# A change to a kernel

A Trainium2 kernel in raw Bass. Each change is traced through the code before it is run; then its result is given, and at the end why.

## The inputs

From the reference program:

~~~python
D_MODEL = 1024
BATCH = 1
SEQ = 512
DEPTH = 1
HGRN_HEADS = 8
HGRN_DK = 128
HGRN_DV = 128
HGRN_WIDTH = HGRN_HEADS * HGRN_DK
HGRN_CHUNK = 64
CONV_CH = D_MODEL // 2
CONV_WIDTH = 31
N_EXPERTS = 16
N_GROUPS = 4
EXPERTS_PER_GROUP = N_EXPERTS // N_GROUPS
TOP_K = 2
EXPERT_FF = 512
IN_COLS = 4 * HGRN_WIDTH + 2 * CONV_CH + 2 * D_MODEL
EPS = 1e-6
kernel_name = "hgrn2_conformer_gated_moe_adaln"
_drawn_inputs = setup_inputs
def setup_inputs(seed: int = 0) -> dict:
    key = jax.random.key(seed)
    ks = jax.random.split(key, 24)
    f32 = jnp.float32
    def nrm(k, shape, scale):
        return jax.random.normal(k, shape, f32) * scale
    H_DV = HGRN_HEADS * HGRN_DV
    return {
        "x": nrm(ks[0], (BATCH, SEQ, D_MODEL), 1.0),
        "c": nrm(ks[1], (BATCH, D_MODEL), 1.0),
        "w_ada": nrm(ks[2], (DEPTH, D_MODEL, 6 * D_MODEL), 0.5 * D_MODEL ** -0.5),
        "b_ada": nrm(ks[3], (DEPTH, 6 * D_MODEL), 0.02),
        "norm_mix_g": 1.0 + nrm(ks[4], (DEPTH, D_MODEL), 0.02),
        "w_in": nrm(ks[5], (DEPTH, D_MODEL, IN_COLS), D_MODEL ** -0.5),
        "hgrn_lb_logits": nrm(ks[6], (DEPTH, HGRN_WIDTH), 0.5),
        "hgrn_onorm_g": 1.0 + nrm(ks[7], (DEPTH, HGRN_HEADS, HGRN_DV), 0.02),
        "w_o_hgrn": nrm(ks[8], (DEPTH, H_DV, D_MODEL), H_DV ** -0.5),
        "conv_w": nrm(ks[9], (DEPTH, CONV_WIDTH, CONV_CH), CONV_WIDTH ** -0.5),
        "conv_b": nrm(ks[10], (DEPTH, CONV_CH), 0.02),
        "conv_ln_g": 1.0 + nrm(ks[11], (DEPTH, CONV_CH), 0.02),
        "conv_ln_b": nrm(ks[12], (DEPTH, CONV_CH), 0.02),
        "w_o_conv": nrm(ks[13], (DEPTH, CONV_CH, D_MODEL), CONV_CH ** -0.5),
        "w_out": nrm(ks[14], (DEPTH, D_MODEL, D_MODEL), D_MODEL ** -0.5),
        "norm_ffn_g": 1.0 + nrm(ks[15], (DEPTH, D_MODEL), 0.02),
        "w_router": nrm(ks[16], (D_MODEL, N_EXPERTS), D_MODEL ** -0.5),
        "router_bias": nrm(ks[17], (N_EXPERTS,), 0.01),
        "w_gate_e": nrm(ks[18], (DEPTH, N_EXPERTS, D_MODEL, EXPERT_FF), D_MODEL ** -0.5),
        "w_up_e": nrm(ks[19], (DEPTH, N_EXPERTS, D_MODEL, EXPERT_FF), D_MODEL ** -0.5),
        "w_down_e": nrm(ks[20], (DEPTH, N_EXPERTS, EXPERT_FF, D_MODEL), EXPERT_FF ** -0.5),
        "final_norm_g": 1.0 + nrm(ks[21], (D_MODEL,), 0.02),
    }
def setup_inputs(seed=0):
    import zlib
    import numpy as np
    out = dict(_drawn_inputs(seed))
    spreads = {}
    factors = {'norm_mix_g': 4.899,
     'hgrn_onorm_g': 22.958,
     'conv_b': 34.136,
     'conv_ln_g': 51.424,
     'conv_ln_b': 64.0,
     'final_norm_g': 7.608,
     'norm_ffn_g': 8.0,
     'router_bias': 8.0}
    for name, (base, spread) in spreads.items():
        noise = np.random.default_rng([zlib.crc32(name.encode()), seed]).standard_normal(out[name].shape)
        drawn = base * np.exp(spread * noise) if base else spread * noise
        out[name] = __import__('jax').numpy.asarray(drawn.astype(out[name].dtype))
    for name, factor in factors.items():
        out[name] = (out[name] * factor).astype(out[name].dtype)
    return out
~~~

## The kernel

This version passes the check below. Parts that the changes do not touch are left out, as marked.

~~~python
from contextlib import ExitStack
import concourse.bass as bass
from concourse import mybir
import numpy as np
F32 = mybir.dt.float32
F32R = mybir.dt.float32r
I32 = mybir.dt.int32
ACT = mybir.ActivationFunctionType
ALU = mybir.AluOpType
AX = mybir.AxisListType
P = 128
T = 512
D = 1024
KT = D // P
# ... lines 15 to 19 left out
CT = CC // P
CW = 31
PADW = CW - 1
NE = 16
FF = 512
EPS = 1e-6
CHW = 256
# ... lines 27 to 35 stand in the diff
FG = FF // GT
NPAIR = 2 * T
PADIDX = 1 << 14
# ... lines 39 to 41 left out
C_ALL = C_WR + KT * NE
K_ID, K_ONE, K_MD, K_MC, K_MV, K_TRI, K_IO = 0, 128, 256, 384, 512, 640, 768
K_W4, K_VAL = K_IO + P, K_IO + P + 4
K_ALL = K_VAL + 2 * TT
def plan():
# ... lines 47 to 54 left out
    for n, (kind, i) in enumerate(chunks):
# ... lines 56 to 58 left out
def trunk_kernel(nc, xT, x, cols, consts, masks, w_ada, b_ada_row, w_in, w_o_hgrn, w_o_conv,
                 w_out, router_bias, g_ffn, g_final, w_gate, w_up, w_down, h2_dram, y_dram,
# ... lines 61 to 63 left out
    for s, (kind, tile, _, _) in enumerate(steps):
        at_step[(kind, tile)] = s
    tmp_no = {}
    for s, (kind, tile, _, _) in enumerate(steps):
# ... lines 68 to 72 left out
    with ctx:
        base = (nc.sbuf_base + 63) // 64 * 64
        top = [base]
        placed = {}
# ... lines 77 to 80 left out
        def at(name, where, shape, dt=F32, plus=0):
            return nc.alloc_sbuf_tensor_at(name, shape, dt, offset=placed[where] + plus)
# ... lines 83 to 115 left out
        xsq = at("xsq", "CS", [P, KT, T])
        ada_r = at("ada_r", "UACC", [P, 4, T], F32, 4 * CT * (T + PADW))
        ada_w = [at(f"ada_w{i}", r, [P, 4, T]) for i, r in
                 enumerate(("F", "K", "Q", "V", "TOT", "OG", "DG", "ST"))]
        cact32 = at("cact32", "TMP", [P, KT, 32])
        on_hi = [at("on0_hi", "ON0", [P, QH, T], F32R), at("on1_hi", "Q", [P, QH, T], F32R)]
        on_lo = [at("on0_lo", "ON0", [P, QH, T], F32R, 8192), at("on1_lo", "V", [P, QH, T], F32R)]
        mb_t = [at("mb0", "F", [P, 4, T]), at("mb1", "K", [P, 4, T])]
        m_hi = at("m_hi", "CS", [P, KT, T], F32R)
        m_lo = at("m_lo", "TOT", [P, KT, T], F32R)
        ada_acc = at("ada_acc", "UACC", [P, 4, D])
        ada_p = [at("ada_p0", "DG", [P, 4, T]), at("ada_p1", "ST", [P, 4, T])]
        rows = at("rows", "ON0", [P, 4, D])
        x2_t = at("x2_t", "Q", [P, TT, D])
        h2_t = at("h2_t", "F", [P, TT, D])
        h2T = at("h2T", "TOT", [P, KT, T])
# ... lines 132 to 134 left out
        mask_t = at("mask_t", "MASK", [P, NLEV * 64], I32)
        tmp = at("tmp", "TMP", [P, 2, T])
        rst = at("rst", "RST", [P, T])
        sc_T = at("sc_T", "RST", [NE, T])
        mod1 = at("mod1", "SMALL", [P, 16])
        cact = at("cact", "SMALL", [P, 8], F32, 64)
        lbc = at("lbc", "SMALL", [P, 32], F32, 96)
        eps_c = at("eps_c", "SMALL", [P, 1], F32, 224)
# ... lines 143 to 169 stand in the diff
               at("fin2", "HT", [P, 2, D], F32, 16384), at("fin3", "HT", [P, 2, D], F32, 24576)]
        fsq = at("fsq", "ST", [P, D])
        fsq2 = at("fsq2", "ST", [P, D], F32, 4096)
        rt = at("rt", "ON0", [P, 32, TT * NE])
        slot1 = at("slot1", "ON0", [P, 2 * TT, P], F32, 8192)
        job1 = at("job1", "MASK", [P, 2 * TT, NPOS])
        proj = ctx.enter_context(nc.psum_tensor("proj", [P, 2, 512], F32))
        pp = ctx.enter_context(nc.psum_tensor("pp", [P, 1024], F32))
        ha = ctx.enter_context(nc.psum_tensor("ha", [P, 4, 512], F32))
        ident = con_t[:, K_ID:K_ID + P]
# ... lines 180 to 184 left out
        sem = lambda name: ctx.enter_context(nc.semaphore(name))
# ... lines 186 to 271 left out
        s_oj = sem("jobs_one_hot")
        s_ix = sem("index_table_done")
        s_ig = sem("gather_indices_done")
# ... lines 275 to 285 stand in the diff
        s_lf = sem("first_halves_lo_done")
        s_as = sem("ada_columns_summed")
        s_ad = sem("act_transposed")
        s_at = sem("act_copied")
        s_dn = sem("down_done")
# ... lines 291 to 297 stand in the diff
        s_f2 = sem("final_second_added")
        s_fr = sem("final_root_inverted")
        s_fo = sem("final_done")
# ... lines 301 to 305 left out
        def bank_of(s):
            return ha[:, s - 2, :] if s in (2, 3) else proj[:, s % 2, :]
        def tile_ready(eng, s):
            eng.wait_ge(s_tile, s + 1)
        last_step = {n: s for s, (_, _, n, _) in enumerate(steps)}
# ... lines 311 to 319 left out
        for qd in range(2):
# ... lines 321 to 323 left out
            for n, x_ in enumerate(("x1", "x2", "x3", "x4", "x5")):
# ... lines 325 to 342 left out
        assert total_taps == CW * CT
# ... lines 344 to 346 left out
        assert len(ADA_AT) == 16, len(ADA_AT)
# ... lines 348 to 359 left out
            w = w_o_hgrn if kind == "ya" else w_out
            return w[0].rearrange("(k p) n -> p k n", p=P)[:, :, CHW * i:CHW * (i + 1)]
        def chunk_view(ap, n):
            return ap[:, n % 2, :].rearrange("p (k n) -> p k n", k=4 if chunks[n][0] == "yb" else 8)
        def expert_view(s, c):
            return ew[s][c][:, :].rearrange("p (k n) -> p k n", k=2 if c >= 4 else 4)
        def expert_load(eng, e, s, c, part_=None):
            w, kk = (w_gate, 4) if c < 2 else (w_up, 4) if c < 4 else (w_down, 2)
# ... lines 368 to 374 stand in the diff
        NCH = len(chunks)
        @block.sync
        def _(sp):
# ... lines 378 to 396 left out
            for n in range(NCH):
# ... lines 398 to 403 left out
                if chunks[n] == ("wo", 1):
                    sp.wait_ge(s_ml, KT)
                    sp.dma_start(gffn[:, :], g_ffn.broadcast_to([P, D])).then_inc(s_gf, 16)
# ... lines 407 to 433 stand in the diff
            sp.wait_ge(s_jb, 1)
            e2 = sp.value_load(jobs_i[0:1, 2 * MAXR:2 * MAXR + 1], min_val=0, max_val=NE - 1)
            with sp.If(e2 == 1):
                for c in range(6):
                    expert_load(sp, e2, 2, c, 16)
            with sp.Else():
                for c in range(6):
                    expert_load(sp, e2, 2, c)
            last = last_round(sp)
# ... lines 443 to 458 stand in the diff
                sp.wait_ge(s_fo, tt + 1)
                sp.dma_start(out[P * tt:P * (tt + 1), :], fin[tt][:, 0, :]).then_inc(s_out, 16)
            sp.wait_ge(s_out, 16 * TT)
        @block.tensor
        def _(pe):
            def mm3(outap, a_hi, a_lo, b_hi, b_lo, first, last):
                pe.matmul(outap, a_hi, b_hi, start=first, stop=False)
                pe.matmul(outap, a_hi, b_lo, start=False, stop=False)
                return pe.matmul(outap, a_lo, b_hi, start=False, stop=last)
            pe.wait_ge(s_par, 16 * 2)
            def ada_rows(b, h):
                pe.wait_ge(s_ada[2 * b + h], 16)
                for j in range(4):
                    mm = pe.matmul(ha[32 * j:32 * j + 32, b, :], cact32[:, 4 * h + j, :], ada_w[2 * b + h][:, j, :],
# ... lines 473 to 475 left out
            def ada_columns(b):
# ... lines 477 to 481 left out
                for c in range(4):
                    q = 512 * (b % 2) + P * c
                    mm = pe.transpose(pp[:, q:q + P], ada_r[:, b, P * c:P * c + P], ident)
# ... lines 485 to 495 left out
            pe.matmul(pp[:, 0:T], mean_d, xsq[:, 0, :], start=True, stop=True).then_inc(s_p0, 1)
# ... lines 497 to 615 left out
            for s, (kind, tile, n, t) in enumerate(steps):
# ... lines 617 to 632 left out
                else:
                    kk = CT if kind == "yb" else KT
# ... lines 635 to 668 left out
            def logits(tt):
                pe.wait_ge(s_h2c, tt + 1)
                for k in range(KT):
                    mm = pe.matmul(pp[0:NE, P * tt:P * tt + P], cols_t[:, C_WR + NE * k:C_WR + NE * k + NE],
                                   h2T[:, k, P * tt:P * tt + P], start=(k == 0), stop=(k == KT - 1))
# ... lines 674 to 683 left out
            for tt in range(TT):
                mm = pe.transpose(pp[:, 512 + NE * tt:512 + NE * tt + NE], sc_T[:, P * tt:P * tt + P], ident[0:NE, 0:NE])
# ... lines 686 to 688 left out
            pe.matmul(pp[:, 576:640], tri, chosen, start=True, stop=False)
            for t2 in range(TT - 1):
                for tt in range(t2 + 1, TT):
                    pe.matmul(pp[:, 576 + NE * tt:576 + NE * tt + NE], ones, chosen[:, NE * t2:NE * t2 + NE],
                              start=False, stop=(t2 == TT - 2))
            pe.matmul(pp[:, 640:704], ones, chosen, start=True, stop=True).then_inc(s_rk, 1)
            pe.wait_ge(s_oh1, 2 * TT)
            pe.wait_ge(s_oj, 1)
# ... lines 697 to 768 stand in the diff
            eng.wait_ge(s_raw[n % 2], 16 * (n // 2 + 1))
        @block.scalar
        def _(act):
            act.wait_ge(s_par, 16 * 2)
            act.activation(cact[:, :], cols_t[:, C_C:C_C + 8], ACT.Sigmoid).then_inc(s_cs, 1)
            for k in range(KT):
# ... lines 775 to 787 left out
            def ada_out(b):
                act.wait_ge(s_ao, b + 1)
                act.activation(ada_r[:, b, :], ha[:, b, :], ACT.Copy).then_inc(s_ac, 1)
# ... lines 791 to 794 left out
            def half_hi(n, half):
                raw_ready(act, n)
                part_ = slice(1024 * half, 1024 * half + 1024)
                act.activation(w_hi[:, n, part_], w_raw[:, n, part_], ACT.Copy).then_inc(s_hi if half else s_hf, 1)
            load_table(ACT.Sqrt, 0)
            act.wait_ge(s_p0, 1)
            act.activation(rst[:, :], pp[:, 0:T], ACT.Sqrt, bias=eps_c[:, 0:1]).then_inc(s_sq0, 1)
# ... lines 802 to 879 left out
            def item(what):
                if what[0] == "x1":
                    act.wait_ge(s_x1, what[1] + 1)
                    act.activation(kd_t[:, :, :].rearrange("p a b -> p (a b)"),
                                   ha[:, 0:3, :].rearrange("p a b -> p (a b)"), ACT.Copy).then_inc(s_kd, 1)
                elif what[0] == "x3":
                    act.wait_ge(s_x3, what[1] + 1)
                    act.activation(o_t[:, :, :], ha[:, :, :], ACT.Copy).then_inc(s_oc, 1)
                    act.activation(osq[:, :, :], ha[:, :, :], ACT.Square).then_inc(s_oc, 1)
                elif what[0] == "x4":
                    act.wait_ge(s_x4, what[1] + 1)
                    act.activation(osq[:, 0, :], ha[:, 0, :], ACT.Sqrt, scale=1024.0, bias=eps32[:, 0:1]).then_inc(s_rt, 1)
# ... lines 892 to 894 left out
                elif what == ("ln", 1):
                    act.wait_ge(s_l1, 2)
                    act.wait_ge(s_hl, KT)
                    act.activation(rst[:, :], pp[:, 512:1024], ACT.Sqrt, bias=eps_c[:, 0:1]).then_inc(s_la, 1)
# ... lines 899 to 910 left out
                elif what[0] == "row":
                    act.wait_ge(s_ar, what[1] + 1)
                    act.activation(rows[:, 2 * what[1]:2 * what[1] + 2, :].rearrange("p a (b n) -> p (a b) n", b=2),
                                   ha[:, :, :], ACT.Copy).then_inc(s_rw, 1)
            for s, (kind, tile, n, t) in enumerate(steps):
# ... lines 916 to 930 left out
            def h2T_copy(tt):
                act.wait_ge(s_h2p, tt + 1)
                act.activation(h2T[:, :, P * tt:P * tt + P],
                               ha[:, 2 * (tt % 2):2 * (tt % 2) + 2, :].rearrange("p a (k n) -> p (a k) n", n=P),
# ... lines 935 to 939 left out
            act.wait_ge(s_n2, 1)
            act.dma_start(gfin[:, :], g_final.broadcast_to([P, D])).then_inc(s_gl, 16)
# ... lines 942 to 966 stand in the diff
                act.wait_ge(s_f2, tt + 1)
                if tt:
# ... lines 969 to 974 left out
        def _(dve):
# ... lines 976 to 978 left out
            for i in range(GT):
                dve.memset(part[JS * i:JS * i + JS, :], float(i - GT)).then_inc(s_pt, 1)
# ... lines 981 to 992 left out
            dve.tensor_copy(cact32[:, :, :], cact[:, :].rearrange("p (k o) -> p k o", o=1).broadcast_to([P, KT, 32])).then_inc(s_c32, 1)
# ... lines 994 to 1035 left out
            def half_lo(n, half):
                dve.wait_ge(s_hi if half else s_hf, n + 1)
                raw_ready(dve, n)
                part_ = slice(1024 * half, 1024 * half + 1024)
# ... lines 1040 to 1053 left out
            def evacuate(s, kind, tile, n, t):
# ... lines 1055 to 1106 left out
                elif kind == "wo":
# ... lines 1108 to 1114 left out
                    r2 = rst[:, :].rearrange("p (a n) -> p a n", a=2)
                    dve.tensor_tensor(r2, bank.rearrange("p (a n) -> p a n", a=2),
                                      rows[:, 0:1, c0:c0 + CHW].broadcast_to([P, 2, CHW]), ALU.mult).then_inc(free, 1)
                    evacuated(dve, s)
                    xs = x2_t[:, 2 * t:2 * t + 2, c0:c0 + CHW]
                    dve.tensor_tensor(xs, xs, r2, ALU.add).then_inc(s_x2d, 1)
                    if tile == 3:
# ... lines 1122 to 1126 left out
                        dve.wait_ge(s_mp, KT)
# ... lines 1128 to 1135 left out
            def conv(upto):
                while conv_at[0] < min(upto, CW * CT):
                    i = conv_at[0]
                    w, ct = i // CT, i % CT
                    src = u_t[:, ct, w:w + T]
# ... lines 1141 to 1150 left out
            def item(what):
# ... lines 1152 to 1159 left out
                elif what[0] == "lev":
# ... lines 1161 to 1164 left out
                    dst = st_t[:, :, :].rearrange("p u (b two m) -> p u b two m", two=2, m=m)[:, :, :, 1, :]
# ... lines 1166 to 1168 left out
                    dve.copy_predicated(dst, msk.broadcast_to([P, NUNIT, 64 // m, m]),
                                        pp[:, :].rearrange("p (u b m) -> p u b m", u=NUNIT, m=m)).then_inc(s_st, 1)
# ... lines 1171 to 1177 left out
                    dve.tensor_tensor(qv, qv, tv.broadcast_to([P, 1024 // m, m]), ALU.mult).then_inc(s_qu, 1)
                elif what[0] == "x2":
                    qd = what[1]
                    dve.wait_ge(s_x2, qd + 1)
                    dve.tensor_copy(ss_t[:, 0, :], ha[:, 0, :]).then_inc(s_ss, 1)
                    for c in (1, 2):
                        dec = tot[NLEV][:, :].rearrange("p (h c) -> p h c", c=TT)[:, :, c:c + 1]
                        dve.wait_ge(s_ss, 5 * qd + 2 * c - 1)
                        dve.tensor_tensor(ss_t[:, c, :].rearrange("p (h n) -> p h n", h=QH),
                                          ss_t[:, c - 1, :].rearrange("p (h n) -> p h n", h=QH),
                                          dec.broadcast_to([P, QH, DK]), ALU.mult).then_inc(s_ss, 1)
                        dve.wait_ge(s_ss, 5 * qd + 2 * c)
                        dve.tensor_tensor(ss_t[:, c, :], ss_t[:, c, :], ha[:, c, :], ALU.add).then_inc(s_ss, 1)
# ... lines 1191 to 1226 left out
            def ada_half(g):
                col = T * (g // 2)
                dst = ada_acc[:, col // D, col % D:col % D + T]
# ... lines 1230 to 1232 left out
                for k in range(4):
                    if g % 2 or k:
                        dve.wait_ge(s_aa, 4 * g + k)
                    kk = 4 * (g % 2) + k
# ... lines 1237 to 1265 left out
            for tt in range(TT):
                dve.scalar_tensor_tensor(h2_t[:, tt, :], h2_t[:, tt, :], nst[:, 4 + tt:5 + tt], rows[:, 1, :],
# ... lines 1268 to 1274 left out
            def r(i, a=0, b=TT * NE):
# ... lines 1276 to 1281 left out
                go(dve.tensor_tensor(o, a, b, op))
            def by_tt(ap):
                return ap.rearrange("p (a e) -> p a e", a=TT)
# ... lines 1285 to 1291 stand in the diff
            go(dve.tensor_copy(r(0), scores))
            settle()
            v = four(r(1))
# ... lines 1295 to 1299 left out
            top_, low, mid, second = [r(3, 16 * a, 16 * a + 16) for a in range(4)]
# ... lines 1301 to 1305 left out
            tt_(second, low, mid, ALU.max)
            tt_(four(r(6)), v, col(top_).broadcast_to([P, 16, 4]), ALU.is_equal)
            settle()
            gs, geq, geqw, gone = [r(4, 16 * a, 16 * a + 16) for a in range(4)]
            tt_(gs, top_, second, ALU.add)
            tt_(four(r(7)), four(r(6)), w4.broadcast_to([P, 16, 4]), ALU.mult)
            tt_(four(r(9)), v, col(second).broadcast_to([P, 16, 4]), ALU.is_equal)
# ... lines 1313 to 1316 left out
            tt_(four(geq), four(gs), col(r(5, 0, 4)).broadcast_to([P, 4, 4]), ALU.is_equal)
            tt_(four(r(8)), four(r(7)), col(r(5, 16, 32)).broadcast_to([P, 16, 4]), ALU.is_equal)
# ... lines 1319 to 1349 left out
            dve.wait_ge(s_pt, GT)
# ... lines 1351 to 1372 left out
            n_rounds, behind, third, first = [r(27, a, a + 1) for a in range(4)]
# ... lines 1374 to 1392 left out
            for c in range(2 * TT):
                dve.tensor_scalar(slot1[:, c, :].rearrange("p (g s) -> p g s", g=GT),
                                  io[:, 0:JS].rearrange("p (o s) -> p o s", o=1).broadcast_to([P, GT, JS]),
# ... lines 1396 to 1398 left out
            go(dve.tensor_reduce(r(18, 8, 16), rt[:, 15:17, :].rearrange("p c (a e) -> p (c a) e", e=NE), AX.X, ALU.add))
            go(dve.tensor_scalar(lane_(ids, 2), steps_r, first, None, ALU.add))
            go(dve.scalar_tensor_tensor(off_, steps_r, 1.0, third.broadcast_to([P, MAXR]), ALU.mult, ALU.is_ge))
            go(dve.tensor_scalar(skip, steps_r, first, third, ALU.is_ge, ALU.mult))
# ... lines 1403 to 1407 left out
            go(dve.tensor_copy(ide[:, 0:2 * MAXR], ids[:, 0:2 * MAXR]))
            settle()
            tt_(job1[:, :, :], ids.rearrange("p (o j) -> p o j", o=1).broadcast_to([P, 2 * TT, NPOS]),
                col(r(18, 8, 16)).broadcast_to([P, 2 * TT, NPOS]), ALU.is_equal)
            settle()
            dve.memset(nst[:, 0:1], 0.0).then_inc(s_oj, 1)
            ge = rt[:, 0:12, :].rearrange("p a b -> p (a b)")[:, 0:NPOS * NE].rearrange("p (j e) -> p j e", e=NE)
            tt_(ge, ide.rearrange("p (j o) -> p j o", o=1).broadcast_to([P, NPOS, NE]),
                start_b.broadcast_to([P, NPOS, NE]), ALU.is_ge)
            settle()
            go(dve.tensor_reduce(rt[:, 12, 0:NPOS], ge, AX.X, ALU.add))
            settle()
            go(dve.tensor_scalar(jobs_i[:, 0:NPOS], rt[:, 12, 0:NPOS], -1.0, None, ALU.add))
# ... lines 1421 to 1426 stand in the diff
            go(dve.scalar_tensor_tensor(rt[:, 11, 0:NPOS], table, float(GT), part[:, 0:1].broadcast_to([P, NPOS]),
                                        ALU.mult, ALU.add))
# ... lines 1429 to 1468 stand in the diff
                    dve.wait_ge(s_fl[tt], 16)
                    dve.scalar_tensor_tensor(fin[tt][:, 0, :], fin[tt][:, 0, :], wsel[:, 0, tt:tt + 1], x2_t[:, tt, :],
# ... lines 1471 to 1474 left out
                if tt:
# ... lines 1476 to 1479 left out
                    dve.wait_ge(s_f2, q + 1)
                    dve.scalar_tensor_tensor(fin[q][:, 0, :], fin[q][:, 1, :], nst[:, 4 + q:5 + q], gfin[:, :],
# ... lines 1482 to 1488 stand in the diff
                    pool.wait_ge(s_x2, 1)
                    pool.wait_ge(s_ss, 5)
                for l in range(1, NLEV + 1):
                    src = flat(tot[l - 1]).rearrange("p (b two) -> p b two", two=2)
                    if l > 1:
                        pool.wait_ge(s_tot, NLEV * qd + l - 1)
                    pool.tensor_tensor(flat(tot[l]).rearrange("p (b o) -> p b o", o=1), src[:, :, 0:1], src[:, :, 1:2],
# ... lines 1496 to 1502 left out
            for s, (kind, tile, n, t) in enumerate(steps):
# ... lines 1504 to 1513 left out
                for what in SLOT.get(s, ()):
                    if what[0] == "lev" and what[2] > 0:
# ... lines 1516 to 1525 left out
                        pool.tensor_tensor(kv, kv, tv.broadcast_to([P, 1024 // m, m]), ALU.mult).then_inc(s_ku, 1)
# ... lines 1527 to 1530 left out
                if (1, QH - 1) in O_NORM.get(s, ()):
                    pool.wait_ge(s_cl, CT)
# ... lines 1533 to 1578 stand in the diff
    a = {k: np.ascontiguousarray(v) for k, v in inputs.items()}
    def per_channel(v):
        return v.reshape(-1, P).T
    cols = np.concatenate([
# ... lines 1583 to 1586 left out
        a["w_router"].reshape(KT, P, NE).transpose(1, 0, 2).reshape(P, KT * NE)], axis=1)
    one = np.ones((P, P), np.float32)
    consts = np.concatenate([np.eye(P, dtype=np.float32), one, one / D, one / CC, one / DK,
                             np.triu(one, 1), np.tile(np.arange(P, dtype=np.float32), (P, 1)),
                             np.tile(np.array([4, 3, 2, 1], np.float32), (P, 1)),
                             np.array([[c * T + tt * P + p + 1 for c in range(2) for tt in range(TT)]
                                       for p in range(P)], np.float32)], axis=1)
# ... lines 1594 to 1599 left out
    masks = np.concatenate(masks, axis=1).astype(np.int32)
    feed = {
# ... lines 1602 to 1604 left out
        "router_bias": a["router_bias"].reshape(1, NE), "g_ffn": a["norm_ffn_g"].reshape(1, D),
# ... lines 1606 to 1620 left out
~~~

## The check

Each version is built for the chip and then run in the instruction-level simulator with its race detector on. The run must end, and the outputs must be finite and agree with the reference within bounds. A version can fail by a data race, a semaphore race, a deadlock, NaN or inf, wrong values, a read of memory that it has not written, or a refusal by the build. The simulator fills memory that was never written with NaN and refuses most reads of bytes that still belong to an earlier tile.

## Change 1, to the kernel above

~~~diff
--- before.py
+++ after.py
@@ -27,9 +27,9 @@
 NUNIT = QH * TT
 NLEV = 7
 LANES = 3
-GT = 2
+GT = 4
 JS = P // GT
-MAXR = 11
+MAXR = 16
 NPOS = LANES * MAXR
 TBL = (4 * (NPOS + 1) + 31) // 32 * 32
 DG_ = D // GT
@@ -143,27 +143,33 @@
         nst = at("nst", "SMALL", [P, 8], F32, 256)
         wsel = at("wsel", "SMALL", [P, 2, TT], F32, 288)
         nsq = at("nsq", "SMALL", [P, TT, 4], F32, 448)
-        gi = at("gi", "SMALL", [P, 1], I32, 704)
-        si = at("si", "SMALL", [P, 1], I32, 736)
+        gi = [at(f"gi{s}", "SMALL", [P, 1], I32, 512 + 32 * s) for s in range(LANES)]
+        si = [at(f"si{s}", "SMALL", [P, 1], I32, 608 + 32 * s) for s in range(LANES)]
         jobs_i = at("jobs_i", "TABLE", [P, NPOS + 1], I32)
         idx_s = at("idx_s", "TABLE", [P, NPOS], I32, TBL)
-        idx_g = at("idx_g", "TABLE", [P, NPOS], I32, 2 * TBL)
+        idx_g = at("idx_g", "TABLE", [P, NPOS + 1], I32, 2 * TBL)
         part = at("part", "SMALL", [P, 1], F32, 320)
         eps32 = at("eps32", "SMALL", [P, 1], F32, 384)
         ada_s = at("ada_s", "SMALL", [P, 8], F32, 352)
         rb_t = at("rb_t", "SMALL", [P, NE], F32, 768)
         spacer = [at(f"spacer{i}", "SMALL", [P, 1], F32, 832 + 32 * i) for i in range(2)]
         warm = at("warm", "SMALL", [P, 1], F32, 896)
-        slot_at = ((("HT", 0), ("HT", 8192), ("HT", 16384), ("HT", 24576), ("WRAW", 0), ("WRAW", 8192)),
-                   (("UACC", 0), ("UACC", 8192), ("DG", 0), ("WS", 0), ("WS", 8192), ("WS", 16384)),
-                   (("WS", 24576), ("CS", 0), ("CS", 8192), ("ST", 0), ("TOT", 0), ("OG", 0)))
+        slot_at = ((("HT", 0), ("HT", 16384), ("HT", 8192), ("HT", 24576), ("WRAW", 0), ("WRAW", 8192)),
+                   (("UACC", 0), ("WS", 0), ("UACC", 8192), ("WS", 8192), ("DG", 0), ("WS", 16384)),
+                   (("CS", 0), ("TOT", 0), ("CS", 8192), ("OG", 0), ("WS", 24576), ("ST", 0)))
         ew = [[at(f"ew{s}_{c}", r, [P, 2048], F32, o) for c, (r, o) in enumerate(slots)]
               for s, slots in enumerate(slot_at)]
-        xg = at("xg", "F", [P, DG_])
-        y_sb = at("y_sb", "F", [P, DG_], F32, 2048)
-        heT = at("heT", "F", [P, KT // GT, P], F32, 4096)
-        sg_t = at("sg_t", "F", [P, FG], F32, 6144)
-        a_t = at("a_t", "F", [P, FG], F32, 7168)
+        for s in range(LANES):
+            for h in range(2):
+                (r, o), (r2, o2) = slot_at[s][h], slot_at[s][2 + h]
+                assert placed[r2] + o2 == placed[r] + o + 8192
+        both_w = [[at(f"gate_up{s}_{h}", slot_at[s][h][0], [P, 2, 4, FF], F32, slot_at[s][h][1]) for h in range(2)]
+                  for s in range(LANES)]
+        xg = [at(f"xg{s}", "F", [P, DG_], F32, 1024 * s) for s in range(LANES)]
+        y_sb = [at(f"y_sb{s}", "F", [P, DG_], F32, 3072 + 1024 * s) for s in range(LANES)]
+        heT = at("heT", "F", [P, KT // GT, P], F32, 6144)
+        sg_t = at("sg_t", "F", [P, FG], F32, 7168)
+        a_t = at("a_t", "F", [P, FG], F32, 7680)
         aT = at("aT", "K", [P, 4 // GT, P])
         gfin = at("gfin", "TMP", [P, D])
         fin = [at("fin0", "HT", [P, 2, D]), at("fin1", "HT", [P, 2, D], F32, 8192),
@@ -275,11 +281,11 @@
         s_jb = sem("job_table_done")
         s_er = [[sem(f"expert_lane{s}_chunk{c}_loaded") for c in range(6)] for s in range(LANES)]
         s_gc = sem("gather_index_copied")
-        s_g = sem("tokens_gathered")
+        s_g = [sem(f"tokens_gathered{s}") for s in range(LANES)]
         s_xp = sem("tokens_transposed")
         s_he = sem("tokens_copied")
-        s_gt = sem("gate_done")
-        s_up = sem("up_done")
+        s_g1 = sem("gate_up_first_half_done")
+        s_gu = sem("gate_up_done")
         s_sg = sem("silu_done")
         s_a = sem("act_done")
         s_hf = sem("first_halves_hi_done")
@@ -291,7 +297,9 @@
         s_y = sem("y_evacuated")
         s_yc = sem("scatter_index_copied")
         s_sp = [sem(f"spacer{i}_set") for i in range(2)]
-        s_ys = sem("y_scattered")
+        s_ys = [sem(f"y_scattered{s}") for s in range(LANES)]
+        s_rb = sem("router_bias_loaded")
+        s_end = sem("table_end_set")
         s_fl = [sem(f"final_loaded{i}") for i in range(TT)]
         s_gl = sem("final_gain_loaded")
         s_f1 = sem("final_first_added")
@@ -368,7 +376,7 @@
             src = w[0].rearrange("e (k p) n -> p e k n", p=P)[:, bass.ds(e, 1), kk * (c % 2):kk * (c % 2) + kk, :]
             dst = ew[s][c][:, :].rearrange("p (o k n) -> p o k n", o=1, k=kk)
             if part_:
-                dst, src = dst[:, :, 0:1, 0:part_], src[:, :, 0:1, 0:part_]
+                dst, src = dst[0:1, :, 0:1, 0:part_], src[0:1, :, 0:1, 0:part_]
             eng.dma_start(dst, src).then_inc(s_er[s][c], 16)
         def last_round(eng):
             return eng.value_load(jobs_i[0:1, NPOS:NPOS + 1], min_val=5, max_val=MAXR - 1)
@@ -407,27 +415,27 @@
                 if chunks[n] == ("wo", 2):
                     tile_ready(sp, at_step[("ga", 7)])
                     expert_load(sp, 0, 0, 0)
-                    expert_load(sp, 0, 0, 1)
+                    expert_load(sp, 0, 0, 2)
                 if chunks[n] == ("wo", 0):
                     chunk_used(sp, n - 1)
                     sp.dma_start(x2_t[:, :, :], x.rearrange("(a p) d -> p a d", p=P)).then_inc(s_x, 16)
-            expert_load(sp, 0, 0, 2)
+            expert_load(sp, 0, 0, 1)
             expert_load(sp, 0, 0, 3)
             sp.wait_ge(s_lo, NCH)
             expert_load(sp, 0, 0, 4)
             expert_load(sp, 0, 0, 5)
             sp.wait_ge(s_ar, 2)
             sp.wait_ge(s_aa, 16 * 4)
-            for c in range(3):
+            for c in (0, 2, 4):
                 expert_load(sp, NE - 1, 1, c)
             tile_ready(sp, len(steps) - 1)
-            for c in range(3, 6):
+            for c in (1, 3, 5):
                 expert_load(sp, NE - 1, 1, c)
             sp.wait_ge(s_xs, 4 * TT)
-            for c in range(4):
+            for c in (0, 2, 4, 5):
                 expert_load(sp, 1, 2, c)
             sp.wait_ge(s_lg, 1)
-            for c in (4, 5):
+            for c in (1, 3):
                 expert_load(sp, 1, 2, c)
             for c in range(6):
                 sp.wait_ge(s_er[2][c], 16)
@@ -443,16 +451,18 @@
             with sp.Fori(1, last + 1) as r:
                 now = [sp.value_load(jobs_i[0:1, bass.ds(r + MAXR * s, 1)], min_val=0, max_val=NE - 1) for s in range(LANES)]
                 old = [sp.value_load(jobs_i[0:1, bass.ds(r + (MAXR * s - 1), 1)], min_val=0, max_val=NE - 1) for s in range(LANES)]
-                for s, cs in ((0, (0, 1, 2, 3)), (1, (0, 1, 2, 3)), (0, (4, 5)), (2, (0, 1, 2, 3)), (1, (4, 5)), (2, (4, 5))):
+                used = {0: s_g1, 2: s_g1, 1: s_gu, 3: s_gu, 4: s_dn, 5: s_dn}
+                for s, cs in ((0, (0, 2, 1, 3)), (2, (4, 5)), (1, (0, 2, 1, 3)), (0, (4, 5)), (2, (0, 2, 1, 3)), (1, (4, 5))):
                     with sp.If(now[s] == old[s]):
                         for c in cs:
-                            sp.wait_ge(s_gt if c < 2 else s_up if c < 4 else s_dn, r * LANES + (s - LANES + 1))
+                            sp.wait_ge(used[c], r * LANES + (s - LANES + 1))
                             expert_load(sp, now[s], s, c, 16)
                     with sp.Else():
                         for c in cs:
-                            sp.wait_ge(s_gt if c < 2 else s_up if c < 4 else s_dn, r * LANES + (s - LANES + 1))
+                            sp.wait_ge(used[c], r * LANES + (s - LANES + 1))
                             expert_load(sp, now[s], s, c)
-            sp.wait_ge(s_ys, last * (16 * LANES) + (16 * LANES + 16))
+            for s in range(LANES):
+                sp.wait_ge(s_ys[s], last * 16 + 16)
             for tt in range(TT):
                 sp.dma_start(fin[tt][:, :, :], y_dram.rearrange("(c a p) d -> a p c d", c=2, p=P)[tt]).then_inc(s_fl[tt], 16)
             for tt in range(TT):
@@ -697,72 +707,61 @@
             for c in range(2 * TT):
                 mm = pe.matmul(pp[:, 704:704 + NPOS], slot1[:, c, :], job1[:, c, :], start=(c == 0), stop=(c == 2 * TT - 1))
             mm.then_inc(s_ix, 1)
-            def tokens(j, first=False):
-                pe.wait_ge(s_g, j * 16 + 16)
+            gu_ps = [proj[:, 0, 0:2 * FG], proj[:, 1, 0:2 * FG], ha[:, 2, 0:2 * FG]]
+            y_ps = [ha[:, 1, 0:DG_], ha[:, 3, 0:DG_], pp[:, 512:512 + DG_]]
+            def tokens(j, r, s, first=False):
+                pe.wait_ge(s_g[s], r * 16 + 16)
                 if first:
                     pe.wait_ge(s_ig, 1)
                 else:
                     pe.wait_ge(s_he, j)
                 for c in range(KT // GT):
-                    mm = pe.transpose(pp[:, P * c:P * c + P], xg[:, P * c:P * c + P], ident)
+                    mm = pe.transpose(pp[:, P * c:P * c + P], xg[s][:, P * c:P * c + P], ident)
                 mm.then_inc(s_xp, 1)
-            def ff_half(r, s, c, out_ps):
-                pe.wait_ge(s_er[s][c], r * 16 + (32 if s == 2 else 16))
-                w = expert_view(s, c)
+            def gate_up(r, s, h):
+                pe.wait_ge(s_er[s][h], r * 16 + 16)
+                pe.wait_ge(s_er[s][2 + h], r * 16 + 16)
                 for k in range(4):
-                    kb = 4 * (c % 2) + k
+                    kb = 4 * h + k
                     j_, c_ = kb // (KT // GT), kb % (KT // GT)
                     for i in range(GT):
-                        mm = pe.matmul(out_ps[JS * i:JS * i + JS, 0:FG], heT[:, c_, JS * j_:JS * j_ + JS],
-                                       w[:, k, FG * i:FG * i + FG], start=(kb == 0), stop=(kb == KT - 1))
+                        mm = pe.matmul(gu_ps[s][JS * i:JS * i + JS, :], heT[:, c_, JS * j_:JS * j_ + JS],
+                                       both_w[s][h][:, :, k, FG * i:FG * i + FG], start=(kb == 0), stop=(kb == KT - 1))
                 return mm
-            def gate(j, r, s, first=False):
-                pe.wait_ge(s_he, j + 1)
-                if not first:
-                    pe.wait_ge(s_sg, j)
-                ff_half(r, s, 0, proj[:, 0, :])
-                ff_half(r, s, 1, proj[:, 0, :]).then_inc(s_gt, 1)
-            def up(j, r, s, first=False):
-                if not first:
-                    pe.wait_ge(s_a, j)
-                ff_half(r, s, 2, proj[:, 1, :])
-                ff_half(r, s, 3, proj[:, 1, :]).then_inc(s_up, 1)
             def act_t(j, first=False):
                 pe.wait_ge(s_a, j + 1)
                 if not first:
                     pe.wait_ge(s_at, j)
-                for c in range(4 // GT):
-                    mm = pe.transpose(ha[:, 0, P * c:P * c + P], a_t[:, P * c:P * c + P], ident)
-                mm.then_inc(s_ad, 1)
+                pe.transpose(ha[:, 0, 0:P], a_t[:, :], ident).then_inc(s_ad, 1)
             def down(j, r, s, first=False):
                 pe.wait_ge(s_at, j + 1)
                 if not first:
                     pe.wait_ge(s_y, j)
                 for c in (4, 5):
-                    pe.wait_ge(s_er[s][c], r * 16 + (32 if s == 2 else 16))
+                    pe.wait_ge(s_er[s][c], r * 16 + 16)
                     w = expert_view(s, c)
                     for k in range(2):
                         fb = 2 * (c - 4) + k
-                        i_, c_ = fb // (4 // GT), fb % (4 // GT)
                         for i in range(GT):
-                            mm = pe.matmul(ha[JS * i:JS * i + JS, 1, 0:DG_], aT[:, c_, JS * i_:JS * i_ + JS],
+                            mm = pe.matmul(y_ps[s][JS * i:JS * i + JS, :], aT[:, 0, JS * fb:JS * fb + JS],
                                            w[:, k, DG_ * i:DG_ * i + DG_], start=(fb == 0), stop=(fb == 3))
                 mm.then_inc(s_dn, 1)
-            def lane(j, r, s, back, first=False, second=False):
-                gate(j, r, s, first)
+            def lane(j, r, s, back, ahead, first=False, second=False):
+                pe.wait_ge(s_he, j + 1)
+                gate_up(r, s, 0).then_inc(s_g1, 1)
                 if not first:
                     act_t(j - 1, second)
-                up(j, r, s, first)
-                tokens(j + 1)
+                gate_up(r, s, 1).then_inc(s_gu, 1)
+                tokens(j + 1, ahead, (s + 1) % LANES)
                 if not first:
                     down(j - 1, back, (s - 1) % LANES, second)
-            tokens(0, True)
+            tokens(0, 0, 0, True)
             for s in range(LANES):
-                lane(s, 0, s, 0, s == 0, s == 1)
+                lane(s, 0, s, 0, 1 if s == LANES - 1 else 0, s == 0, s == 1)
             last = last_round(pe)
             with pe.Fori(1, last + 1) as r:
                 for s in range(LANES):
-                    lane(r * LANES + s, r, s, r if s else r - 1)
+                    lane(r * LANES + s, r, s, r if s else r - 1, r + 1 if s == LANES - 1 else r)
             act_t(last * LANES + (LANES - 1))
             down(last * LANES + (LANES - 1), last, LANES - 1)
         def raw_ready(eng, n):
@@ -942,25 +941,25 @@
             act.wait_ge(s_lg, 1)
             act.activation(sc_T[:, :], pp[0:NE, 0:T], ACT.Sigmoid).then_inc(s_sc, 1)
             load_table(ACT.Silu, 4)
-            def silu(j, first=False):
-                act.wait_ge(s_gt, j + 1)
+            def silu(j, s, first=False):
+                act.wait_ge(s_gu, j + 1)
                 if not first:
                     act.wait_ge(s_a, j)
-                act.activation(sg_t[:, :], proj[:, 0, 0:FG], ACT.Silu).then_inc(s_sg, 1)
+                act.activation(sg_t[:, :], [proj[:, 0, 0:FG], proj[:, 1, 0:FG], ha[:, 2, 0:FG]][s], ACT.Silu).then_inc(s_sg, 1)
             def tokens_out(j, first=False):
                 act.wait_ge(s_xp, j + 1)
                 if not first:
-                    act.wait_ge(s_up, j)
+                    act.wait_ge(s_gu, j)
                 act.activation(heT[:, :, :].rearrange("p c n -> p (c n)"), pp[:, 0:DG_], ACT.Copy).then_inc(s_he, 1)
             tokens_out(0, True)
             act.wait_ge(s_jb, 1)
             for s in range(LANES):
-                silu(s, s == 0)
+                silu(s, s, s == 0)
                 tokens_out(s + 1)
             last = last_round(act)
             with act.Fori(1, last + 1) as r:
                 for s in range(LANES):
-                    silu(r * LANES + s)
+                    silu(r * LANES + s, s)
                     tokens_out(r * LANES + (s + 1))
             load_table(ACT.Sqrt, 5)
             for tt in range(TT):
@@ -1285,7 +1284,7 @@
             def largest(o, src):
                 go(dve.tensor_reduce(o, src, AX.X, ALU.max))
             w4 = con_t[:, K_W4:K_W4 + 4].rearrange("p (o e) -> p o e", o=1)
-            dve.wait_ge(s_ys, 16)
+            dve.wait_ge(s_rb, 16)
             dve.wait_ge(s_sT, 1)
             scores = pp[:, 512:512 + TT * NE]
             tt_(by_tt(r(1)), by_tt(scores), rb_t[:, :].rearrange("p (o e) -> p o e", o=1).broadcast_to([P, TT, NE]), ALU.add)
@@ -1421,6 +1420,7 @@
             go(dve.tensor_scalar(jobs_i[:, NPOS:NPOS + 1], n_rounds, -1.0, None, ALU.add))
             settle()
             dve.memset(nst[:, 1:2], 0.0).then_inc(s_jb, 1)
+            dve.memset(idx_g[:, NPOS:NPOS + 1], 0).then_inc(s_end, 1)
             dve.wait_ge(s_ix, 1)
             table = pp[:, 704:704 + NPOS]
             go(dve.tensor_scalar(rt[:, 10, 0:NPOS], table, 0.0, float(PADIDX), ALU.is_equal, ALU.mult))
@@ -1429,40 +1429,48 @@
             settle()
             tt_(idx_s[:, :], rt[:, 10, 0:NPOS], rt[:, 11, 0:NPOS], ALU.add)
             settle()
-            dve.tensor_single_scalar(idx_g[:, :], idx_s[:, :], GT * T - 1, ALU.bitwise_and).then_inc(s_ig, 1)
+            dve.tensor_single_scalar(idx_g[:, 0:NPOS], idx_s[:, :], GT * T - 1, ALU.bitwise_and).then_inc(s_ig, 1)
             for i in range(1, GT):
                 tk = slice(JS * i, JS * i + JS)
                 go(dve.tensor_copy(rows[tk, 3, 0:DG_], rows[tk, 3, DG_ * i:DG_ * i + DG_]))
             settle()
-            def product(j, first=False):
+            def product(j, s, first=False):
                 dve.wait_ge(s_sg, j + 1)
-                dve.wait_ge(s_up, j + 1)
                 if not first:
                     dve.wait_ge(s_ad, j)
-                dve.tensor_tensor(a_t[:, :], proj[:, 1, 0:FG], sg_t[:, :], ALU.mult).then_inc(s_a, 1)
+                dve.tensor_tensor(a_t[:, :], [proj[:, 0, FG:2 * FG], proj[:, 1, FG:2 * FG], ha[:, 2, FG:2 * FG]][s], sg_t[:, :],
+                                  ALU.mult).then_inc(s_a, 1)
             def act_out(j, first=False):
                 dve.wait_ge(s_ad, j + 1)
                 if not first:
                     dve.wait_ge(s_dn, j)
-                dve.tensor_copy(aT[:, :, :].rearrange("p c n -> p (c n)"), ha[:, 0, 0:FG]).then_inc(s_at, 1)
-            def y_out(j):
+                dve.tensor_copy(aT[:, 0, :], ha[:, 0, 0:P]).then_inc(s_at, 1)
+            def y_out(j, r, s, first=False):
                 dve.wait_ge(s_dn, j + 1)
-                dve.wait_ge(s_ys, j * 16 + 16)
-                dve.tensor_tensor(y_sb[:, :], ha[:, 1, 0:DG_], rows[:, 3, 0:DG_], ALU.mult).then_inc(s_y, 1)
-            def lane(j, first=False, second=False):
                 if not first:
-                    act_out(j - 1, second)
-                product(j, first)
-                if not first:
-                    y_out(j - 1)
-            for s in range(LANES):
-                lane(s, s == 0, s == 1)
+                    dve.wait_ge(s_ys[s], r * 16)
+                dve.tensor_tensor(y_sb[s][:, :], [ha[:, 1, 0:DG_], ha[:, 3, 0:DG_], pp[:, 512:512 + DG_]][s],
+                                  rows[:, 3, 0:DG_], ALU.mult).then_inc(s_y, 1)
+            product(0, 0, True)
+            for s in range(1, LANES):
+                act_out(s - 1, s == 1)
+                product(s, s)
+                y_out(s - 1, 0, s - 1, True)
+            act_out(LANES - 1)
+            product(LANES, 0)
+            y_out(LANES - 1, 0, LANES - 1, True)
+            for s in range(1, LANES):
+                act_out(LANES + s - 1)
+                product(LANES + s, s)
+                y_out(LANES + s - 1, 1, s - 1)
             last = last_round(dve)
-            with dve.Fori(1, last + 1) as rr:
+            with dve.Fori(2, last + 1) as rr:
                 for s in range(LANES):
-                    lane(rr * LANES + s)
+                    act_out(rr * LANES + (s - 1))
+                    product(rr * LANES + s, s)
+                    y_out(rr * LANES + (s - 1), rr if s else rr - 1, (s - 1) % LANES)
             act_out(last * LANES + (LANES - 1))
-            y_out(last * LANES + (LANES - 1))
+            y_out(last * LANES + (LANES - 1), last, LANES - 1)
             dve.wait_ge(s_gl, 16)
             for tt in range(TT + 1):
                 if tt < TT:
@@ -1482,7 +1490,7 @@
                                              ALU.mult, ALU.mult).then_inc(s_fo, 1)
         @block.gpsimd
         def _(pool):
-            pool.dma_start(rb_t[:, :], router_bias.broadcast_to([P, NE])).then_inc(s_ys, 16)
+            pool.dma_start(rb_t[:, :], router_bias.broadcast_to([P, NE])).then_inc(s_rb, 16)
             def totals(qd):
                 pool.wait_ge(s_fd, 4 * qd + 4)
                 if qd:
@@ -1533,46 +1541,53 @@
                     pool.memset(ada_acc[:, :, :], 0.0).then_inc(s_az, 1)
             h2_parts = h2_dram.rearrange("t (j n) -> (t j) n", j=GT)
             y_parts = y_dram.rearrange("t (j n) -> (t j) n", j=GT)
-            def gather(j, at_, first=False):
+            def gather(j, at_, s, first=False):
                 if not first:
-                    pool.wait_ge(s_xp, j)
-                    pool.wait_ge(s_g, j * 16)
-                pool.tensor_copy(gi[:, :], idx_g[:, bass.ds(at_, 1)]).then_inc(s_gc, 1)
+                    pool.wait_ge(s_xp, j - (LANES - 1))
+                pool.tensor_copy(gi[s][:, :], idx_g[:, bass.ds(at_, 1)]).then_inc(s_gc, 1)
                 pool.wait_ge(s_gc, j + 1)
                 pool.wait_ge(s_sp[0], j + 1)
                 pool.tensor_tensor(spacer[0][:, :], ones[:, 0:1], ones[:, 0:1], ALU.mult).then_inc(s_sp[0], 1)
-                pool.indirect_dma_start(xg[:, :], None, h2_parts,
-                                        bass.IndirectOffsetOnAxis(ap=gi[:, 0:1], axis=0)).then_inc(s_g, 16)
-            def scatter(j, at_):
-                pool.wait_ge(s_ys, j * 16 + 16)
-                pool.tensor_copy(si[:, :], idx_s[:, bass.ds(at_, 1)]).then_inc(s_yc, 1)
+                pool.indirect_dma_start(xg[s][:, :], None, h2_parts,
+                                        bass.IndirectOffsetOnAxis(ap=gi[s][:, 0:1], axis=0)).then_inc(s_g[s], 16)
+            def scatter(j, r, at_, s, first=False):
+                if not first:
+                    pool.wait_ge(s_ys[s], r * 16)
+                pool.tensor_copy(si[s][:, :], idx_s[:, bass.ds(at_, 1)]).then_inc(s_yc, 1)
                 pool.wait_ge(s_yc, j + 1)
                 pool.wait_ge(s_y, j + 1)
                 pool.wait_ge(s_sp[1], j + 1)
                 pool.tensor_tensor(spacer[1][:, :], ones[:, 0:1], ones[:, 0:1], ALU.mult).then_inc(s_sp[1], 1)
-                pool.indirect_dma_start(y_parts, bass.IndirectOffsetOnAxis(ap=si[:, 0:1], axis=0), y_sb[:, :], None,
-                                        bounds_check=GT * NPAIR - 1, oob_is_err=False).then_inc(s_ys, 16)
+                pool.indirect_dma_start(y_parts, bass.IndirectOffsetOnAxis(ap=si[s][:, 0:1], axis=0), y_sb[s][:, :], None,
+                                        bounds_check=GT * NPAIR - 1, oob_is_err=False).then_inc(s_ys[s], 16)
             for sp_ in range(2):
                 pool.tensor_tensor(spacer[sp_][:, :], ones[:, 0:1], ones[:, 0:1], ALU.mult).then_inc(s_sp[sp_], 1)
             pool.wait_ge(s_h2w, 16 * TT)
             pool.wait_ge(s_h2p, TT)
             pool.wait_ge(s_ig, 1)
-            gather(0, 0, True)
-            gather(1, MAXR)
+            pool.wait_ge(s_end, 1)
             for s in range(LANES):
-                gather(s + 2, (s + 2) % LANES * MAXR + (s + 2) // LANES)
+                gather(s, s * MAXR, s, True)
+            for s in range(LANES):
+                gather(LANES + s, s * MAXR + 1, s)
                 if s:
-                    scatter(s - 1, (s - 1) * MAXR)
+                    scatter(s - 1, 0, (s - 1) * MAXR, s - 1, True)
+            gather(2 * LANES, 2, 0)
+            scatter(LANES - 1, 0, (LANES - 1) * MAXR, LANES - 1, True)
+            for s in range(1, LANES):
+                gather(2 * LANES + s, s * MAXR + 2, s)
+                scatter(LANES + s - 1, 1, (s - 1) * MAXR + 1, s - 1)
             last = last_round(pool)
-            with pool.Fori(1, last + 1) as r:
+            with pool.Fori(2, last + 1) as r:
                 for s in range(LANES):
-                    gather(r * LANES + (s + 2), r + ((s + 2) % LANES * MAXR + (s + 2) // LANES))
+                    gather(r * LANES + (LANES + s), r + (s * MAXR + 1), s)
                     if s:
-                        scatter(r * LANES + (s - 1), r + (s - 1) * MAXR)
+                        scatter(r * LANES + (s - 1), r, r + (s - 1) * MAXR, s - 1)
                     else:
-                        scatter(r * LANES - 1, r + (LANES - 1) * MAXR - 1)
-            scatter(last * LANES + (LANES - 1), last + (LANES - 1) * MAXR)
-            pool.wait_ge(s_g, last * (16 * LANES) + (16 * LANES + 32))
+                        scatter(r * LANES - 1, r - 1, r + (LANES - 1) * MAXR - 1, LANES - 1)
+            scatter(last * LANES + (LANES - 1), last, last + (LANES - 1) * MAXR, LANES - 1)
+            for s in range(LANES):
+                pool.wait_ge(s_g[s], last * 16 + 32)
 def kernel(**inputs):
     import concourse.bacc as _bacc
     from concourse.bass_utils import run_bass_kernel_spmd as _run
~~~

### Trace

**Step 1. Hunks in order.**
- Constants: GT 4, MAXR 16, so JS=32, FG=128, DG_=256, NPOS=48.
- Buffers: `gi`, `si`, `xg`, `y_sb` one per lane; `idx_g` one column longer; `slot_at` permuted; `both_w` aliases pairs of `ew`.
- Semaphores: `s_g`, `s_ys` become lists; `s_g1`, `s_gu`, `s_rb`, `s_end` are new; `s_gt`, `s_up` are gone.
- `expert_load`: the token load becomes partition 0 only.
- SP: preload order, round waits through `used`, final `s_ys` waits.
- PE: `gu_ps`, `y_ps`, `gate_up`, changed `s_er` thresholds, `tokens(j, r, s)`.
- ACT: `silu`, `tokens_out` wait on `s_gu`.
- DVE: `s_rb`, `s_end` memset, per-lane banks, peeled rounds.
- Pool: per-lane gather and scatter, peeled rounds.

**Step 2. Space and offsets.** In SMALL, `nsq` is 64 bytes at 448, ending at 512. `gi` takes 512, 544, 576 and `si` takes 608, 640, 672, ending before `rb_t` at 768. In F, `xg` fills 0 to 3072, `y_sb` 3072 to 6144, `heT` 1024 bytes to 7168, `sg_t` to 7680, `a_t` to 8192. TBL is (196+31)//32*32 = 224, and `idx_g` uses 49*4 = 196 of it. The view `ge` needs 48*16 = 768 elements and `rt[:, 0:12, :]` holds 12*64 = 768. `job1` needs 8*48*4 = 1536 bytes beside the mask's 7*64*4 = 1792. The TABLE size is left out. These fit as far as they are printed.

**Step 3. Weight pairs and preloads.** `both_w` needs chunk 2+h exactly 8192 bytes after chunk h. HT 0/8192, HT 16384/24576, UACC, WS and CS are adjacent by offset. TOT/OG is checked by the assert, and `m_lo` (16384 bytes at TOT) already spans that pair. The preload groups still fill the same regions at each point: lane 1 first takes UACC, UACC, DG (`for c in (0, 2, 4)`), then the three WS places; lane 2 first takes CS, CS, WS 24576, ST, then TOT and OG. The permutation is consistent.

**Step 4. Matmul shapes and PSUM.** For each i, the output is partitions 32i to 32i+31, columns 0 to 255, from a 32-column stationary slice and a [P,2,128] moving slice. Each i owns a quadrant, and the Trainium skill's PSUM page limits a `first_mm` clear to the bank times the written quadrants, so four groups do not clear one another. Gate and up share one instruction, hence one group. The banks are proj 0, proj 1, ha 2 for gate/up; ha 1, ha 3, pp upper for y; pp lower for tokens; ha 0 for the transpose. The table in pp 704:752 is read by DVE before `s_ig`, and lane 2's first down comes later, behind `s_at`. Could `gate_up` overwrite a bank that product(j-3) reads? It waits `s_he` >= j+1; ACT sets that after silu(j-1), which waited `s_a` >= j-1. That closes it. For y, `pe.wait_ge(s_y, j)` orders the reuse.

**Step 5. Gathers.** gather(3) waits `s_xp` >= 1, which tokens(0) sets, before overwriting `xg[0]`. gather(6) waits 4. The last body gather at last=15, s=2 reads column 15+33 = 48, which is inside 49 and was written by the `s_end` memset. tokens(j+1, r+1, 0) waits `s_g[0]` >= (last+1)*16+16, and lane 0 gets exactly last+2 gathers. The tail wait of last*16+32 agrees.

**Step 6. Scatters.** y_out(3, 1, 0) waits `s_ys[0]` >= 16, set by scatter(0). In the loop, s=0 gives y_out(3rr-1, rr-1, 2), waiting (rr-1)*16 on lane 2, which has had rr-1 earlier scatters. `rb_t` has its own `s_rb`, so no 16 offset is owed. The counts hold.

**Step 7. Possible cycle on SP.** In round 1 the order is lane 0 chunks (`s_g1`, `s_gu` >= 1), then lane 2 chunks 4 and 5 with `s_dn` >= 3. down(2) runs inside PE's j=3, whose gate/up weights were queued just before, and it uses lane 2's older down weights. Then lane 1 waits >= 2, lane 0's 4 and 5 wait `s_dn` >= 1, lane 2 waits `s_g1`, `s_gu` >= 3, and lane 1's 4 and 5 wait `s_dn` >= 2. PE needs each only after it is issued, so there is no cycle.

**Step 8. Does PE wait for lane 2's current weights?** Producers of `s_er[2][c]`: the speculative `expert_load(sp, 1, 2, c)` brings 16. SP then does `sp.wait_ge(s_er[2][c], 16)`, waits `s_jb`, and issues a second load in either branch, `expert_load(sp, e2, 2, c, 16)` or `expert_load(sp, e2, 2, c)`, bringing 32. Round r adds another 16, giving 16r+32. The diff leaves that second load in place.

The consumer was `r * 16 + (32 if s == 2 else 16)`. It is now `pe.wait_ge(s_er[s][h], r * 16 + 16)` for every lane, and the same in `down`. At r=0, s=2 PE waits for 16, which the speculative load alone meets. PE then reads `both_w[2][h]` and `expert_view(2, c)`, the bytes the second load writes.

**Step 9. Does anything else order them?** PE's other waits before the `gate_up` read include `s_he` >= 3, `s_g`, `s_ig`, `s_a` and `s_at`, all from ACT, DVE and Pool, and `s_er[0]` and `s_er[1]` >= 16, which loads that SP issued before the second one meet. None of those engines waits on `s_er[2]` in the printed lines. SP issues the second load after `s_jb`, which is a lower bound for the write and says nothing of its completion. With e2 equal to 1 the write is still 16 elements of partition 0 per chunk, which PE reads too, so the overlap exists in both branches.

**Step 10. Later rounds.** At r=1 PE waits for 32, which the second load supplies, while the round's own load ends at 48. SP issues it after `s_g1` or `s_gu` reaches 3, and PE at j=5 has nothing forcing its completion. Every lane 2 round therefore reads one load too early. SP may also issue round 1's load while the second load is in flight, since `s_g1` = 3 no longer implies 32; that would be two unordered writes into `ew[2][c]` sharing a semaphore. The DMA page of the Trainium skill gives no order between DMAs except the completion count.

**Step 11. Weighing.** The first fault met is PE's round 0 lane 2 read of `ew[2]` against SP's replacement load: unordered on every schedule, with the detector on. Stale experts would also give wrong values, and the shared semaphore could be flagged from round 1, but both come later. The build, space, gather and bank checks showed no refusal. The forecast is a data race on lane 2's expert weights.

Verdict before the run: it fails with a data race (chance of passing: 4 in 100).

### Result

The version read memory that it had not written, or went out of bounds.

~~~text
RuntimeError: Attempt to read data for sbuf tensor gate_up0_0_152 (id: 109) accessed memory that's potentially conflicting with
  - ew0_0_134 (line 82, 
~~~

## Trying a fix

The message refuses a read of `gate_up0_0_152` (id 109) because its bytes belong to `ew0_0_134`, allocated through `at` at line 82. The change made `both_w[s][h]` a separate tensor over chunks h and 2 + h, but `expert_load` still writes those chunks through `ew[s][c]`. PE's first `gate_up` on lane 0 reads the alias. A repair must write and read gate and up weights under one name; mending `expert_load` covers all lanes and keeps the single matmul with [P, 2, 128] columns. Chunk c is slice c // 2 of pair c % 2. Chunks 4 and 5 stay in `ew`. The separate race of steps 8 to 10 stands behind this: lane 2 has an extra load, so all three `s_er` waits need `r * 16 + 32` there.

~~~diff
--- before.py
+++ after.py
@@ -375,5 +375,8 @@
             w, kk = (w_gate, 4) if c < 2 else (w_up, 4) if c < 4 else (w_down, 2)
             src = w[0].rearrange("e (k p) n -> p e k n", p=P)[:, bass.ds(e, 1), kk * (c % 2):kk * (c % 2) + kk, :]
-            dst = ew[s][c][:, :].rearrange("p (o k n) -> p o k n", o=1, k=kk)
+            if c < 4:
+                dst = both_w[s][c % 2][:, c // 2:c // 2 + 1, :, :]
+            else:
+                dst = ew[s][c][:, :].rearrange("p (o k n) -> p o k n", o=1, k=kk)
             if part_:
                 dst, src = dst[0:1, :, 0:1, 0:part_], src[0:1, :, 0:1, 0:part_]
@@ -720,6 +723,6 @@
                 mm.then_inc(s_xp, 1)
             def gate_up(r, s, h):
-                pe.wait_ge(s_er[s][h], r * 16 + 16)
-                pe.wait_ge(s_er[s][2 + h], r * 16 + 16)
+                pe.wait_ge(s_er[s][h], r * 16 + (32 if s == 2 else 16))
+                pe.wait_ge(s_er[s][2 + h], r * 16 + (32 if s == 2 else 16))
                 for k in range(4):
                     kb = 4 * h + k
@@ -739,5 +742,5 @@
                     pe.wait_ge(s_y, j)
                 for c in (4, 5):
-                    pe.wait_ge(s_er[s][c], r * 16 + 16)
+                    pe.wait_ge(s_er[s][c], r * 16 + (32 if s == 2 else 16))
                     w = expert_view(s, c)
                     for k in range(2):
~~~

The destination keeps its shape [P, 1, 4, FF] and its bytes, while the written tensor becomes the one PE reads. Both halves of each pair are preloaded in the same group, so no old owner should be needed between them. Lane 2 counts 16 before the job table, 32 after it and 16 more per round, matching its waits. The main risk is a later fault that the early stop hid, or ownership judged per whole tensor. Chance of passing: 82 in 100.

The patched version passed the check.

The run confirms the two parts together; neither was tested alone, and the patched version was not run on a chip. Writing through `both_w` changes the tensor's name and no byte, which satisfies the ownership check. The three `s_er` waits change the program and close lane 2's race, with no more order than its extra load needs. No part of the change is given up except the lowered `s_er` waits of lane 2. `ew[s][0]` to `ew[s][3]` stay allocated unused.

## Why change 1 failed

The deciding rule is stated in the check: most reads of bytes that still belong to an earlier tile are refused, the matmul's read here among them. A semaphore does not change the owner. Before the change one name, `ew`, served loads and matmuls.

The data would be the same on a chip; for this failure only the checker objects.

The lane 2 race is separate and real: PE's wait must count every load added to that semaphore up to the one whose data it reads. `(32 if s == 2 else 16)` protected them before.

The trace in hindsight. Step 3's offsets are right, but the step stopped short. It treated `both_w` as an address question ("needs chunk 2+h exactly 8192 bytes after chunk h") and never asked under which name the bytes are written. The `dst` line of `expert_load`, beside the matmul operand in `gate_up` and the check's ownership rule, showed the refusal.

Step 11 then wrongly named the lane 2 race as the first fault met. Even with that race present, lane 0's read at j=0 comes before any lane 2 matmul in PE's program order.

Steps 8 to 10 do stand as a second fault. The failing run stopped without reporting it, and no run tried the new name without the raised waits. On a chip, PE could read lane 2 weights while a load is landing (not run).

To carry over. When a change adds a second named tensor over the same bytes to widen an operand, check that the writers use that name too; matching offsets and a satisfied semaphore do not pass an ownership check. To tell which fault a run reports first, follow each engine from its first pass and see which faulty read it reaches first.
